# A change to a kernel

A Trainium2 kernel in raw Bass. Each change is traced through the code before it is run; then its result is given, and at the end why.

## The inputs

From the reference program:

~~~python
D_MODEL = 1024
BATCH = 1
SEQ = 256
DEPTH = 2
GRID_W = 64
CTX_LEN = 256
HEAD_DIM = 64
ROPE_BASE = 10000.0
EPS = 1e-6
NEG_INF = -1e30
ATTN_SCALE = HEAD_DIM ** -0.5
Q_BLOCK = 128
CHUNK = 128
A_GROUPS = 4
A_GROUP_DIM = 128
A_WIDTH = A_GROUPS * A_GROUP_DIM
B_HEADS = 4
B_QK_WIDTH = 2 * B_HEADS * HEAD_DIM
B_V_DIM = 2 * HEAD_DIM
B_V_WIDTH = B_HEADS * B_V_DIM
KV_START = 2 * A_WIDTH + B_QK_WIDTH
EVEN_IN = 2 * A_WIDTH + 2 * B_QK_WIDTH + B_V_WIDTH
EVEN_OUT = A_WIDTH + B_V_WIDTH
C_HEADS = 16
C_KV_HEADS = 4
C_GROUP = C_HEADS // C_KV_HEADS
WINDOW = 128
C_Q_WIDTH = C_HEADS * HEAD_DIM
C_KV_WIDTH = C_KV_HEADS * HEAD_DIM
C_IN = C_Q_WIDTH + 2 * C_KV_WIDTH
FFN_HIDDEN = ((8 * D_MODEL + 3 * 256 - 1) // (3 * 256)) * 256
N_EVEN = (DEPTH + 1) // 2
N_ODD = DEPTH // 2
CHUNK_2 = 64
SWA_HEADS = 8
SWA_KV_HEADS = 2
SWA_GROUP = SWA_HEADS // SWA_KV_HEADS
SWA_WINDOW = 128
SWA_WIN_CHUNKS = (SWA_WINDOW + CHUNK_2 - 1) // CHUNK_2
RWKV_HEADS = 4
RWKV_W_RANK = 64
def setup_inputs(seed=0):
    out = dict(first_inputs(seed))
    for name, value in second_inputs(seed + 1).items():
        if name != "x":
            out[name + "_2"] = value
    return out
def setup_inputs(seed=0):
    import zlib
    import numpy as np
    out = dict(_drawn_inputs(seed))
    spreads = {}
    factors = {'norm1_g': 4.962,
     'norm2_g': 4.889,
     'sgu_b': 2.839,
     'diff_lq1': 8.0,
     'diff_lk1': 2.965,
     'diff_lq2': 2.913,
     'diff_subln_g': 6.918,
     'odd_sink': 8.0,
     'swa_sinks_2': 8.0,
     'rwkv_w_up_2': 4.546,
     'rwkv_a0_2': 8.0,
     'rwkv_k_k_2': 6.424,
     'rwkv_k_a_2': 4.824,
     'rwkv_gn_g_2': 5.117,
     'rwkv_gn_b_2': 8.0,
     'gate_bias_2': 4.828,
     'router_b_2': 5.618}
    for name, (base, spread) in spreads.items():
        noise = np.random.default_rng([zlib.crc32(name.encode()), seed]).standard_normal(out[name].shape)
        drawn = base * np.exp(spread * noise) if base else spread * noise
        out[name] = __import__('jax').numpy.asarray(drawn.astype(out[name].dtype))
    for name, factor in factors.items():
        out[name] = (out[name] * factor).astype(out[name].dtype)
    return out
~~~

## The kernel

This version passes the check below. Parts that the changes do not touch are left out, as marked.

~~~python
from contextlib import ExitStack
from itertools import product
import numpy as np
import concourse.bass as bass
from concourse import mybir
F32 = mybir.dt.float32
F32R = mybir.dt.float32r
U32 = mybir.dt.uint32
ALU = mybir.AluOpType
ACT = mybir.ActivationFunctionType
AX_X = mybir.AxisListType.X
P = 128
D = 1024
KD = D // P
T = 256
# ... lines 16 to 33 left out
CHUNK = 4
RING = 11
SPLIT = 6
AHEAD = 4
# ... lines 38 to 41 left out
BR_K = (4, 2, 2, 2)
UNITS_FFN = 2 * FH + KD
ALPHA = 4.0 ** 0.25
SCR = 23040
NARROW = 32
C_SWA, C_RWKV, C_FOX, C_DSA, C_GATE = 0, 768, 1792, 2564, 3272
# ... lines 48 to 52 left out
for _l in range(2):
# ... lines 54 to 62 left out
    at, out = 0, {}
# ... lines 64 to 67 left out
PO, NPAR = offsets(PARAM_COLS)
CO, NCON = offsets(CONST_COLS)
# ... lines 70 to 105 left out
    low = (r // 2 == c64 // 2) & (r > c64)
    high = (r // 2 == c64 // 2) & (r < c64)
# ... lines 108 to 118 left out
ADA_BATCHES = ((0, 4), (4, 8), (8, 12), (12, 16), (16, 20), (20, 24))
# ... lines 120 to 122 left out
PAIRS = [(i, j) for i in (0, 2, 3, 1) for j in range(KD)]
# ... lines 124 to 131 left out
def mixer_fill():
    order = []
    def gate(n):
        order.append(("gate", n))
    def branch(n):
# ... lines 137 to 156 left out
    branch(KD)
    assert sum(n for kind, n in order if kind == "gate") == len(PAIRS) * KD
    assert sum(n for kind, n in order if kind == "branch") == len(PAIRS)
# ... lines 160 to 165 stand in the diff
    def tiles(name, idx, cols, k=KD, row=0, width=P):
        for c in cols:
            for kk in range(k):
                blocks.append((name, idx, row + kk * P, c, width))
    def group(cols):
        assert len(cols) == GROUP
        for kk in range(KD):
# ... lines 173 to 178 left out
        for kk in range(KD):
# ... lines 180 to 182 left out
        for kk in range(KD):
# ... lines 184 to 218 left out
    for l in range(2):
# ... lines 220 to 224 left out
        for kk in range(KD):
            blocks.append((w, (l,), kk * P, (C_DSA + 256, C_DSA + 640), 64))
        tiles(w, (l,), [C_FOX + 768], width=4)
        tiles(w, (l,), [C_SWA + 640])
# ... lines 229 to 245 stand in the diff
        if l == 0:
# ... lines 247 to 249 left out
        else:
            for e in range(EXPERTS):
                starts.append(len(blocks) // CHUNK)
                for q in range(UNITS):
                    for kk in range(KD):
                        for name in ("exp_w1_2", "exp_w3_2"):
                            for f in range(2 * q, min(2 * q + 2, FH)):
                                blocks.append((name, (0, e), kk * P, f * P, P))
                for half in range(2):
                    for f in range(FH):
# ... lines 260 to 266 stand in the diff
            return ctx.enter_context(nc.sbuf_tensor(name, [P, *shape], dt))
        def sem(name):
            return ctx.enter_context(nc.semaphore(name))
        with ExitStack() as streaming:
            ring = streaming.enter_context(nc.sbuf_tensor("ring", [P, RING, CHUNK * P], F32))
            WH = streaming.enter_context(nc.sbuf_tensor("WH", [P, SPLIT, CHUNK * P], F32R))
            WL = streaming.enter_context(nc.sbuf_tensor("WL", [P, SPLIT, CHUNK * P], F32R))
        with ExitStack() as weighing:
            weighing.enter_context(nc.sbuf_tensor("under_slots", [P, (RING + 2 * SPLIT) * CHUNK * P], F32))
            YEH = weighing.enter_context(nc.sbuf_tensor("YEH", [P, 2, D], F32R))
            YEL = weighing.enter_context(nc.sbuf_tensor("YEL", [P, 2, D], F32R))
        with ExitStack() as late:
            late.enter_context(nc.sbuf_tensor("under_late", [P, (RING + 2 * SPLIT) * CHUNK * P + KD * TT + NPAR + CO["rot"][0]], F32))
# ... lines 280 to 282 left out
        with ExitStack() as rounding:
            rounding.enter_context(nc.sbuf_tensor("under_rounded", [P, (RING + 2 * SPLIT) * CHUNK * P], F32))
            XR = rounding.enter_context(nc.sbuf_tensor("XR", [P, KD, TT], F32R))
        slots = sb("slots", RING + 2 * SPLIT, CHUNK * P)
        X = sb("X", KD, TT)
# ... lines 288 to 293 left out
        with ExitStack() as feed_forward:
            def ffb(name, *shape, dt=F32):
                return feed_forward.enter_context(nc.sbuf_tensor(name, [P, *shape], dt))
            AH, AL = ffb("AH", KD, TT, dt=F32R), ffb("AL", KD, TT, dt=F32R)
            HH, HL = ffb("HH", FH, TT, dt=F32R), ffb("HL", FH, TT, dt=F32R)
            SQ, RS = ffb("SQ", KD, TT), ffb("RS", TT)
            TMP = ffb("TMP", 2, TT)
        with ExitStack() as projecting:
            PH = projecting.enter_context(nc.sbuf_tensor("PH", [P, KD, TT], F32R))
            projecting.enter_context(nc.sbuf_tensor("gap0", [P, 4096], F32))
            CL = projecting.enter_context(nc.sbuf_tensor("CL", [P, KD, TT], F32R))
            CH1 = projecting.enter_context(nc.sbuf_tensor("CH1", [P, KD, T], F32R))
            PL = projecting.enter_context(nc.sbuf_tensor("PL", [P, KD, TT], F32R))
        with ExitStack() as routing:
            def rtb(name, *shape, dt=F32):
                return routing.enter_context(nc.sbuf_tensor(name, [P, *shape], dt))
# ... lines 310 to 323 left out
        with ExitStack() as ending:
            ending.enter_context(nc.sbuf_tensor("under_tokens", [P, 2 * KD * TT], F32))
# ... lines 326 to 328 left out
        AHN, ALN, HHN, HLN = narrow(AH), narrow(AL), narrow(HH), narrow(HL)
# ... lines 330 to 335 stand in the diff
        NORM, ADA = bank[6], bank[7]
        FIRST_NORM = bank[5]
        ROWS_EVEN, ROWS_ODD = bank[6], bank[7]
# ... lines 339 to 343 left out
        def pr(name, a=0, b=None):
            lo, hi = PO[name]
            return par[:, lo + a:(hi if b is None else lo + b)]
        def cn(name, a=0, b=None):
            lo, hi = CO[name]
# ... lines 349 to 399 left out
        CAT2 = A[:, :, :].rearrange("p a b -> p (a b)")[:, 0:2560].rearrange("p (a b) -> p a b", a=10)
# ... lines 401 to 454 left out
        w_loaded = [sem(f"w_loaded{i}") for i in range(RING)]
        w_taken, w_read = sem("w_taken"), sem("w_read")
# ... lines 457 to 461 left out
        a_lo = sem("a_lo")
        gemm_done, gemm_free = sem("gemm_done"), sem("gemm_free")
        w_hi, split_begun = sem("w_hi"), sem("split_begun")
# ... lines 465 to 470 left out
        n_sq, n_mm, n_root, n_x, n_a = sem("norm_sq"), sem("norm_mm"), sem("norm_root"), sem("norm_x"), sem("norm_a")
        n_mean, n_c, n_sum = sem("norm_mean"), sem("norm_centred"), sem("norm_sum")
        n_first = sem("norm_first_sum")
        n_out = sem("norm_written")
# ... lines 475 to 478 left out
        at_s, at_m, at_e, at_n = sem("att_scores"), sem("att_max"), sem("att_exp"), sem("att_normed")
# ... lines 480 to 482 left out
        ready = sem("ready")
# ... lines 484 to 505 left out
        def unit(q, k, nk, mask, sink, vals, dst, last=True, bias=None, half=None):
# ... lines 507 to 563 left out
            return slice(n * HD, (n + 1) * HD)
        def head_cols(m):
# ... lines 566 to 571 stand in the diff
                if whole(n):
                    sp.wait_ge(w_read, read_count(n) + 1)
                else:
                    sp.wait_ge(w_taken, split_index(n) + 1)
            first_par, first_con = slice(0, FIRST_PAR), slice(0, FIRST_CON)
            sp.dma_start(par[:, first_par], params[:, first_par]).then_inc(cond_in, 16)
            for s in range(RING):
                sp.dma_start(ring[:, s, :], stream[s]).then_inc(w_loaded[s], 16)
                if s == 0:
                    sp.dma_start(con[:, first_con], consts[:, first_con]).then_inc(first_in, 16)
                if s == 7:
                    sp.dma_start(X[:, :, :], xin).then_inc(x_in, 16)
# ... lines 584 to 599 left out
            for p in range(TILE_PAIRS * EXPERTS):
# ... lines 601 to 621 left out
                sp.dma_start(pair(p), experts[bass.ds(which[ROUNDS[k][0]] * TILE_PAIRS + r, 1)]).then_inc(pair_loaded[p % PAIR_SLOTS], 16)
# ... lines 623 to 626 left out
                    sp.dma_start(out[t, :, cols], ZO[:, t, cols]).then_inc(out_done, 16)
# ... lines 628 to 634 stand in the diff
                    pe.wait_ge(w_loaded[slot], 16 * (n // CHUNK // RING + 1))
                    st["free"] += 1
                return ring[:, slot, c * P:(c + 1) * P]
            def read_signal(ins):
                if st["free"]:
                    ins.then_inc(w_read, st["free"])
                    st["free"] = 0
            def mm(o, l, r, start, stop, end=False):
                ins = pe.matmul(o, l, r, start=start, stop=stop)
                if end:
                    ins.then_inc(gemm_done, 1)
                else:
                    read_signal(ins)
# ... lines 648 to 653 stand in the diff
                return bank[u % BANKS]
            def tile(rhs, k, tt, m=P):
                b = unit_begin()
                for kk in range(k):
                    w = weight(st["n"])
                    mm(b[0:m, 0:tt], w[:, 0:m], rhs(kk), kk == 0, kk == k - 1, kk == k - 1)
                    st["n"] += 1
            def split_tile(o, hi, lo, k, fresh=False, hidden=False):
                for kk in range(k):
                    if fresh:
                        pe.wait_ge(a_lo, st["alo"] + kk + 1)
# ... lines 665 to 671 left out
                    wh, wl = (W[:, s % SPLIT, c][:, 0:o.shape[0]] for W in (WH, WL))
# ... lines 673 to 680 left out
            def split_group(tts, hi, lo, fresh=True):
                units = [unit_begin()[:, 0:tt] for tt in tts]
                for kk in range(KD):
# ... lines 684 to 687 left out
                    for t, (o, tt) in enumerate(zip(units, tts)):
                        wh, wl = (W[:, s % SPLIT, t * P:(t + 1) * P] for W in (WH, WL))
# ... lines 690 to 720 left out
            def early_tile(ni, o, width, last):
                for kk in range(KD):
# ... lines 723 to 727 left out
                    wh, wl = (W[:, s % SPLIT, c] for W in (WH, WL))
                    hi, lo = EARLY_HI[:, kk, 0:width], early_lo_of(ni)[:, kk, 0:width]
# ... lines 730 to 739 left out
            def norm_step(ni, kk):
# ... lines 741 to 753 left out
                if kk == back_at:
                    for t in range(T // P):
                        pe.wait_ge(n_spread, spread_before(ni) + t + 1)
# ... lines 757 to 767 stand in the diff
            def out_projection(high, low, tt, ni):
                split_group((tt,) * GROUP, lambda kk, n: high[:, kk, 0:n], lambda kk, n: low[:, kk, 0:n])
                st["alo"] += KD
                for j in range(GROUP, KD):
# ... lines 772 to 778 stand in the diff
                    first = at == 0
                    if first:
                        pe.wait_ge(w_taken, s + 1)
                    wh, wl = (W[:, s % SPLIT, at:at + n * P] for W in (WH, WL))
                    for t, o in enumerate(units):
                        tok = slice(t * P, (t + 1) * P)
                        ins = pe.matmul(o, hi[:, kk, tok], wh, start=kk == 0, stop=False)
                        if first and t == 0:
                            ins.then_inc(split_begun, 1)
# ... lines 788 to 793 left out
            def skip_to_chunk():
                st["n"] += -st["n"] % CHUNK
            def whole_end():
                st["free"] += 1
            def ada_quad(rows, g, h):
                lo, hi = next(b for b in ADA_BATCHES if b[0] <= g < b[1])
# ... lines 800 to 812 left out
            def ada_turn(row):
                b = st["ada"]
                lo, hi = ADA_BATCHES[b]
# ... lines 816 to 866 left out
            def attention(us, kind, early, late=None):
                pairs, per = len(us) // 2, 2 if kind == "odd" else 1
# ... lines 869 to 885 left out
                            ins.then_inc(at_s, 1)
# ... lines 887 to 892 stand in the diff
                            if p >= 2:
# ... lines 894 to 931 left out
            def ready_wait():
                st["ready"] += 1
                pe.wait_ge(ready, st["ready"])
            def gates(n):
                for _ in range(n):
                    g, kk = divmod(st["gate"], KD)
# ... lines 938 to 953 stand in the diff
                ins = pe.matmul(o, hi, WHE[:, s, at:at + w], start=start, stop=False)
# ... lines 955 to 958 left out
            def dispatch():
                pe.wait_ge(gemm_free, st["u"])
                pe.wait_ge(route_tables, 2)
# ... lines 962 to 968 stand in the diff
                    for c in range(4):
                        ins = pe.transpose(bank[2 + 2 * t + dh][:, c * P:(c + 1) * P], X[:, 4 * dh + c, t * P:(t + 1) * P], ident)
# ... lines 971 to 987 left out
            def gather(g, n):
                first, count = GATHERS[g]
                b, blocks = gathered_bank(g, n), 4 // count
# ... lines 991 to 1269 left out
            whole_end()
# ... lines 1271 to 1276 stand in the diff
                projection(T, m=4, apart=True)
                split_tok_tiles(2, 1, apart=True)
                split_tok_tiles(2, 1, apart=True)
# ... lines 1280 to 1419 left out
                gates(TAIL_GATES[1])
                ready_wait()
                dup_unit(cn("blk64"), YS[:, :, :].rearrange("p a b -> p (a b)"), 512)
# ... lines 1423 to 1429 stand in the diff
                    ffn(2, T, 6, early=5)
                else:
                    skip_to_chunk()
                    experts()
        @block.scalar
        def _(act):
            st = dict(u=0, a=0, t=0, g=0, tmp=0, c=0, h=0, ada=0, p=0, pair=0, early=0)
            def f(o, i, fn, **kw):
                return nc.scalar.activation(o, i, fn, **kw)
            def copy_rows(rows, row):
                act.wait_ge(ada_row, st["ada"] + 1)
                f(row[:, :], rows[:, :], ACT.Copy).then_inc(ada_copied, 1)
# ... lines 1442 to 1456 left out
            def early_norm(ni, high, bias, eps, begin, limits):
                after = limits[-1]
                f(small(160, 1), pr("eps6"), ACT.Sqrt)
                for j in range(KD):
                    high_to(limits[min(j + 1, KD - 1)])
                    act.wait_ge(gemm_free, begin + j + 1)
                    if j == 0 and early_shift(ni) is not None:
                        f(EARLY_HI[:, :, SHIFT_COL], early_shift(ni), ACT.Copy)
                        f(EARLY_HI[:, :, GAIN_COL], early_gain(ni), ACT.Copy)
                    if ni < 5:
                        f(SQ[:, j, 0:T], X[:, j, 0:T], ACT.Square).then_inc(n_sq, 1)
                    f(EARLY_HI[:, j, 0:T], X[:, j, 0:T], ACT.Copy, scale=early_gain(ni)[:, j:j + 1]).then_inc(early_hi, 1)
                high_to(after + 2)
                if ni < 5:
                    norm_root(ni, T, eps)
                else:
                    high_to(after + 3)
                    for j in range(KD):
                        act.wait_ge(n_c, KD * (ni - 5) + j + 1)
                        f(SQ[:, j, 0:T], X[:, j, 0:T], ACT.Square).then_inc(n_sq, 1)
                    high_to(after + 6)
                    norm_root(ni, T, eps)
# ... lines 1479 to 1497 stand in the diff
                    f(token_root[:, 0:tt // P], NORM[:, 0:tt // P], ACT.Sqrt, bias=eps).then_inc(n_root, 1)
                    return
                f(RS[:, 0:tt], (NORM if ni else FIRST_NORM)[:, 0:tt], ACT.Sqrt, bias=eps).then_inc(n_root, 1)
            def norm_written(ni, tt, high, bias):
                if high is not None:
                    for j in range(KD):
                        act.wait_ge(n_x, KD * ni + j + 1)
# ... lines 1505 to 1513 left out
            def x_written(ni, bias):
                for j in range(KD):
                    act.wait_ge(n_x, KD * ni + j + 1)
                    f(X[:, j, 0:T], SQ[:, j, 0:T], ACT.Identity, bias=bias(j, 0)).then_inc(n_out, 1)
            def attention(us, kind, gates_at=None):
                pairs, per = len(us) // 2, 2 if kind == "odd" else 1
# ... lines 1520 to 1584 left out
            def diff_sqrt(n):
                h, cols = diff_part(n)
                act.wait_ge(diff_mean, n + 1)
                f(SQM[:, 4 + h, cols], DIFF(n), ACT.Sqrt, bias=pr("eps6")).then_inc(diff_root, 1)
            def diff_high(n):
                h, cols = diff_part(n)
                act.wait_ge(diff_normed, n + 1)
                f(PH[:, 4 + h, cols], CAT0[:, 4 + h, cols], ACT.Copy).then_inc(a_hi, 1)
            def gates(l, n):
                for p in range(st["p"], st["p"] + n):
                    i, j = PAIRS[p]
                    g = l * len(PAIRS) + p
                    act.wait_ge(gate_mm, g + 1)
                    if slot_before(p) is not None and slot_before(p) >= 0:
# ... lines 1599 to 1607 stand in the diff
                        act.wait_ge(split_begun, s - SPLIT + 2)
                    f(WH[:, s % SPLIT, :], ring[:, c % RING, :], ACT.Copy).then_inc(w_hi, 1)
                    st["c"] += 1
# ... lines 1611 to 1750 left out
            tail = ffn(0, 2, TT)
# ... lines 1752 to 1758 left out
            for j in range(KD):
                act.wait_ge(at_out, 16 + 2 * (j + 1))
                f(CH1[:, j, :], CAT1[:, j, :], ACT.Copy).then_inc(a_hi, 1)
# ... lines 1762 to 1770 stand in the diff
                act.wait_ge(fox_e, l + 1)
                f(FC[0:4, 3, :], FC[0:4, 3, :], ACT.Ln, bias=1.0).then_inc(fox_ln, 1)
# ... lines 1773 to 1796 left out
                for j in range(KD):
                    act.wait_ge(gate_used, l * len(PAIRS) + len(PAIRS) - KD + j + 1)
                    f(PLN[:, j, 0:T], ACC[:, j, :], ACT.Copy, scale=0.5).then_inc(a_hi, 1)
# ... lines 1800 to 1807 left out
                if l == 0:
                    st["u"] = UB[l]["ffn"]
                    tail = ffn(4, 2, T, between, early=True)
# ... lines 1811 to 1826 stand in the diff
            def free(ins):
# ... lines 1828 to 1844 left out
            def norm(ni, tt, gain, shift, high, low, gains_of=None, between=None):
# ... lines 1846 to 1850 left out
                if 0 < ni < 5:
# ... lines 1852 to 1855 left out
                    root = NORM
                else:
                    link(V.reciprocal(RS[:, 0:tt], RS[:, 0:tt]))
                    root = RS
# ... lines 1860 to 1863 left out
                dst = X if shift is None else SQ
                lows = 0
                for j in range(KD + 1):
# ... lines 1867 to 1876 left out
                    upto = j + 1 if between is not None and j < AHEAD else j
# ... lines 1878 to 1889 left out
            def early_norm(ni, gain, shift, high, low, after, dsts, finals=None):
                u0 = st["u"]
                low_to(after + 2)
                sums = RS[:, 0:T] if ni < 5 else RS[:, T:2 * T]
                if ni >= 5:
                    dve.wait_ge(n_mean, ni - 4)
                    for j in range(KD):
                        V.tensor_tensor(X[:, j, 0:T], X[:, j, 0:T], MEAN[:, 0:T], ALU.subtract).then_inc(n_c, 1)
                    low_to(after + 3)
                    for j in range(1, KD):
                        dve.wait_ge(n_sq, KD * ni + j + 1)
                        if j > 1:
                            dve.wait_ge(n_square_sum, (KD - 1) * (ni - 5) + j - 1)
                        V.tensor_tensor(sums, SQ[:, 0, 0:T] if j == 1 else sums, SQ[:, j, 0:T],
                                        ALU.add).then_inc(n_square_sum, 1)
                    low_to(after + 6)
                dve.wait_ge(n_root, ni + 1)
                link(V.reciprocal(token_root[:, 0:T // P], token_root[:, 0:T // P]))
                for t in range(T // P):
                    V.tensor_scalar(sums[:, t * P:(t + 1) * P], ident, token_root[:, t:t + 1], float(D),
                                    ALU.mult, ALU.mult).then_inc(n_spread, 1)
                if ni < 5:
                    low_to(after + 4)
                dve.wait_ge(n_back, ni)
                root = RS[:, T:2 * T] if ni < 5 else RS[:, 0:T]
# ... lines 1915 to 1923 stand in the diff
                    if j % 2 == 0:
                        early_kept(ni, u0, j // 2, dsts[j // 2:j // 2 + 1])
# ... lines 1926 to 1932 stand in the diff
                    ins.then_inc(a_lo, 1)
                low_to(after + 14)
                early_centred(ni, u0, 0, dsts, finals)
            def early_low(ni, j):
# ... lines 1937 to 1942 left out
                V.scalar_tensor_tensor(early_lo_of(ni)[:, j, 0:T], X[:, j, 0:T], early_gain(ni)[:, j:j + 1],
                                       EARLY_HI[:, j, 0:T].bitcast(F32), ALU.mult, ALU.subtract).then_inc(early_lo, 1)
            def early_kept(ni, u0, n0, dsts):
                root = RS[:, T:2 * T] if ni < 5 else RS[:, 0:T]
# ... lines 1947 to 1974 left out
            def projections(k, outs, limit, ni=None, tt=T, taken=0):
                end, done = PROJ_START[k] + taken, 0
                st["c"] = max(st["c"], end)
                for d, chunks, put in outs:
                    end += chunks
                    low_to(min(PROJ_START[k] + limit, end + AHEAD))
                    b = take()[0:d.shape[0], 0:d.shape[1]]
                    free(V.tensor_copy(d, b) if put is None else put(d, b))
                    if ni is not None:
                        done += 1
                        summed(ni, tt, done - 2, st["u"] - 1)
                        if ni in EARLY and done < KD:
                            early_low(ni, done - 2)
                if ni is not None:
                    summed(ni, tt, KD - 1, st["u"])
                    if ni in EARLY:
                        early_low(ni, KD - 2)
                        early_low(ni, KD - 1)
# ... lines 1993 to 1997 left out
            def grouped(j):
                return KD if j == 0 else 0 if j < GROUP else 2
# ... lines 2000 to 2019 left out
            def attention(us, kind):
                diff, pairs = kind == "even", len(us) // 2
# ... lines 2022 to 2037 left out
                def copy_out(p):
# ... lines 2039 to 2044 stand in the diff
                            V.tensor_tensor(CL[:, 0:4, :], CAT0[:, 0:4, :], PH[:, 0:4, :].bitcast(F32),
                                            ALU.subtract).then_inc(a_lo, 4)
# ... lines 2047 to 2066 left out
                    if s:
                        normalise(s - 1)
# ... lines 2069 to 2074 stand in the diff
                st["g"] += pairs
            def branches(l, n):
                for p in range(st["p"], st["p"] + n):
                    i, j = PAIRS[p]
                    b, kept = take()[:, 0:T], gate_slot(p)
                    dve.wait_ge(gate_kept, l * len(PAIRS) + p + 1)
# ... lines 2081 to 2355 left out
            def residual_parts(j, b, tt, gate):
                for s in range(tt // T):
                    cols = slice(s * T, (s + 1) * T)
                    if gate is None:
                        ins = V.tensor_tensor(X[:, j, cols], X[:, j, cols], b[:, cols], ALU.add)
                    elif gate is ALPHA:
                        ins = V.scalar_tensor_tensor(X[:, j, cols], X[:, j, cols], ALPHA, b[:, cols], ALU.mult, ALU.add)
                    else:
# ... lines 2364 to 2369 stand in the diff
                src = ADA[:, at + 2 * lo:at + 2 * hi].rearrange("p (j s) -> p j s", s=2)
                bias = pr(f"ada_b{l}", lo, hi).unsqueeze(2).broadcast_to([P, hi - lo, 2])
                link(V.tensor_tensor(mod[:, l, lo:hi, :], src, bias, ALU.add))
# ... lines 2373 to 2486 left out
            early_norm(3, lambda j, s: modg[:, 3, j, s:s + 1], lambda j, s: mod[:, 1, 24 + j, s:s + 1], AHN, ALN,
# ... lines 2488 to 2494 stand in the diff
                tiles_ += [x[:, j, :] for x in (FQ, FK, DQ, DQI) for j in range(2)] + [DKI[:, 0, :]]
# ... lines 2496 to 2685 left out
                link(V.tensor_tensor(YC, YC, BON, ALU.add))
# ... lines 2687 to 2692 stand in the diff
                    branches(l, 1)
                    if j >= 2:
                        merged_low(l, j - 2)
# ... lines 2696 to 2705 stand in the diff
                    early_norm(5, lambda j, s: pr("ln1g_0", j, j + 1), lambda j, s: pr("ln1b_0", j, j + 1), AHN, ALN,
                               FFN_START[4] + AHEAD, early_hidden_tiles(range(2)))
# ... lines 2708 to 2710 left out
                if l == 0:
                    ffn(4, 2, T, 6, None, first=ALPHA, early=5)
                    settled()
# ... lines 2714 to 2720 stand in the diff
    u = 20 + 8 + 4 + KD + 2 * UNITS_FFN
# ... lines 2722 to 2747 left out
def down_chunks(j):
# ... lines 2749 to 2764 stand in the diff
TURNED_AT = {5: 0, 9: 1, 13: 2, 17: 3, 21: 4}
# ... lines 2766 to 2773 left out
    return sum(tiles_of(n) for n in range(k))
# ... lines 2775 to 2814 left out
    at = TILE_PAIRS * rounds.index(k)
# ... lines 2816 to 2824 left out
    return gathered_units(g) - (4 if g else 0)
# ... lines 2826 to 2833 stand in the diff
    a = {k: np.asarray(v) for k, v in inputs.items()}
    plan = stream_plan()[0]
    chunks = len(plan) // CHUNK
    stream = np.zeros((chunks, P, CHUNK * P), np.float32)
    for n, blk in enumerate(plan):
# ... lines 2839 to 2842 left out
        dst = stream[n // CHUNK, :, (n % CHUNK) * P:(n % CHUNK + 1) * P]
# ... lines 2844 to 2852 left out
    def put(name, v):
        lo, hi = PO[name]
# ... lines 2855 to 2875 left out
    for l in range(2):
# ... lines 2877 to 2884 left out
        lo, hi = PO[f"fbias_{l}"]
# ... lines 2886 to 2889 left out
    rows = np.stack([a["ln_g_2"][1, 1], a["ln_b_2"][1, 1]])[None]
# ... lines 2891 to 2897 stand in the diff
    r = run(nc, [arrays], core_ids=[0])
    y = r.results[0]["out"]
    return np.ascontiguousarray(y.reshape(1, T, D))
~~~

## The check

Each version is built for the chip and then run in the instruction-level simulator with its race detector on. The run must end, and the outputs must be finite and agree with the reference within bounds. A version can fail by a data race, a semaphore race, a deadlock, NaN or inf, wrong values, a read of memory that it has not written, or a refusal by the build. The simulator fills memory that was never written with NaN and refuses most reads of bytes that still belong to an earlier tile.

## Change 1, to the kernel above

~~~diff
--- before.py
+++ after.py
@@ -160,6 +160,7 @@
     return order
 def stream_plan():
     blocks, starts, projections = [], [], []
+    gate_chunks_of, branch_chunks_of = [], []
     def pad():
         while len(blocks) % CHUNK:
             blocks.append(None)
@@ -229,17 +230,25 @@
         for kk in range(KD):
             blocks.append((w, (l,), kk * P, (C_DSA + 320, C_DSA + 704), (64, 4)))
         wide(w, (l,), C_FOX + 512, 2)
-        gates = [(i, j, kk) for i, j in PAIRS for kk in range(KD)]
-        branches = list(PAIRS)
+        gate_blocks = [(w, (l,), kk * P, C_GATE + i * D + j * P, P) for i, j in PAIRS for kk in range(KD)]
+        branch_blocks = [("w_branch_2", (l,), (sum(BR_K[:i]) + kk) * P, j * P, P) for i, j in PAIRS for kk in range(BR_K[i])]
+        branch_blocks += [None] * (-len(branch_blocks) % CHUNK)
+        gate_at, branch_at, pair = 0, 0, 0
+        gate_chunks_of.append([])
+        branch_chunks_of.append([])
         for kind, n in mixer_fill():
-            if kind == "gate":
-                for i, j, kk in gates[:n]:
-                    blocks.append((w, (l,), kk * P, C_GATE + i * D + j * P, P))
-                gates = gates[n:]
-            else:
-                for i, j in branches[:n]:
-                    tiles("w_branch_2", (l,), [j * P], BR_K[i], sum(BR_K[:i]) * P)
-                branches = branches[n:]
+            for _ in range(n if kind == "gate" else sum(BR_K[i] for i, j in PAIRS[pair:pair + n])):
+                if kind == "gate":
+                    if gate_at % CHUNK == 0:
+                        gate_chunks_of[l].append(len(blocks) // CHUNK)
+                        blocks += gate_blocks[gate_at:gate_at + CHUNK]
+                    gate_at += 1
+                else:
+                    if branch_at % CHUNK == 0:
+                        branch_chunks_of[l].append(len(blocks) // CHUNK)
+                        blocks += branch_blocks[branch_at:branch_at + CHUNK]
+                    branch_at += 1
+            pair += n if kind == "branch" else 0
         pad()
         projections.append(len(blocks) // CHUNK)
         outward("w_out_2", (l,))
@@ -260,7 +269,7 @@
                         for c in range(KD // 2):
                             blocks.append(("exp_w2_2", (0, e), f * P, half * 512 + c * P, P))
     pad()
-    return blocks, starts, projections
+    return blocks, starts, projections, gate_chunks_of, branch_chunks_of
 def build(nc, stream, experts, params, consts, xin, final_rows, out):
     with ExitStack() as ctx:
         def sb(name, *shape, dt=F32):
@@ -330,6 +339,8 @@
         PHN, PLN, CLN = narrow(PH), narrow(PL), narrow(CL)
         EARLY_HI, EARLY_LO = (buffer[:, :, NARROW:NARROW + T + 2] for buffer in (AH, AL))
         SHIFT_COL, GAIN_COL = T, T + 1
+        XL = sb("XL", KD, T, dt=F32R)
+        XRN = XR[:, :, 0:T]
         A = sb("A", KD, TT)
         S = sb("S", SCR)
         bank = [ctx.enter_context(nc.psum_tensor(f"bank{i}", [P, 512], F32)) for i in range(8)]
@@ -566,6 +577,7 @@
             h = 2 * (m % 2) + m // 4
             return slice(h * 64, (h + 1) * 64)
         block = ctx.enter_context(nc.Block())
+        unit_blocks, step_blocks = [], []
         @block.sync
         def _(sp):
             def slot_left(n):
@@ -628,7 +640,7 @@
             sp.wait_ge(out_done, 16 * 4)
         @block.tensor
         def _(pe):
-            st = dict(n=0, u=0, a=0, t=0, g=0, s=0, h=0, ada=0, p=0, alo=0, free=0, ready=0, gate=0)
+            st = dict(layer=0, branch=0, n=0, u=0, a=0, t=0, g=0, s=0, h=0, ada=0, p=0, alo=0, free=0, ready=0, gate=0)
             def weight(n):
                 slot, c = (n // CHUNK) % RING, n % CHUNK
                 if c == 0:
@@ -648,6 +660,7 @@
                 return ins
             def unit_begin():
                 u = st["u"]
+                unit_blocks.append(st["gate"])
                 if u >= BANKS:
                     pe.wait_ge(gemm_free, u - BANKS + 1)
                 st["u"] += 1
@@ -757,11 +770,11 @@
                         ins = pe.matmul(NORM[:, t * P:(t + 1) * P], cn("mean_d"), sums[:, t * P:(t + 1) * P], start=True, stop=True)
                     ins.then_inc(n_back, 1)
             def projection_group(*tts, apart=False):
-                hi, lo = (PHN, PLN) if apart else (PH, PL)
+                hi, lo = (XRN, XL) if apart else (PH, PL)
                 split_group(tts, lambda kk, tt: hi[:, kk, 0:tt], lambda kk, tt: lo[:, kk, 0:tt])
                 st["alo"] += KD
             def projection(tt, m=P, fresh=False, apart=False):
-                hi, lo = (PHN, PLN) if apart else (PH, PL)
+                hi, lo = (XRN, XL) if apart else (PH, PL)
                 split_tile(unit_begin()[0:m, 0:tt], lambda kk: hi[:, kk, 0:tt], lambda kk: lo[:, kk, 0:tt], KD, fresh)
                 if fresh:
                     st["alo"] += KD
@@ -772,7 +785,7 @@
                     split_tile(unit_begin()[:, 0:tt], lambda kk: high[:, kk, 0:tt], lambda kk: low[:, kk, 0:tt], KD)
                 norm_end(ni, tt)
             def split_tok_tiles(tiles, n, apart=False):
-                hi, lo = (PHN, PLN) if apart else (PH, PL)
+                hi, lo = (XRN, XL) if apart else (PH, PL)
                 units = [unit_begin()[:, 0:n * P] for _ in range(tiles)]
                 for kk in range(KD):
                     at, s = st["n"] % CHUNK * P, st["s"]
@@ -887,6 +900,8 @@
                 scores(0)
                 for p in range(pairs + 2):
                     early(p)
+                    if kind == "second":
+                        step_blocks.append(st["gate"])
                     if 1 <= p <= pairs:
                         if kind != "odd":
                             pe.wait_ge(at_n, a0 + 2 * p)
@@ -938,16 +953,27 @@
                     if kk == 0 and g >= 2:
                         pe.wait_ge(gate_kept, g - 1)
                     o = bank[6 + g % 2][:, 0:T]
-                    ins = pe.matmul(o, weight(st["n"]), X[:, kk, 0:T], start=kk == 0, stop=kk == KD - 1)
+                    k, at = divmod(st["gate"], CHUNK)
+                    c = split_index(gate_chunk(k))
+                    wh, wl = (W[:, c % SPLIT, at * P:(at + 1) * P] for W in (WH, WL))
+                    if at == 0:
+                        pe.wait_ge(w_taken, c + 1)
+                    ins = pe.matmul(o, wh, XRN[:, kk, :], start=kk == 0, stop=False)
+                    if at == 0:
+                        ins.then_inc(split_begun, 1)
+                    read_signal(pe.matmul(o, wh, XL[:, kk, :], start=False, stop=False))
+                    ins = pe.matmul(o, wl, XRN[:, kk, :], start=False, stop=kk == KD - 1)
                     if kk == KD - 1:
                         ins.then_inc(gate_mm, 1)
-                    else:
-                        read_signal(ins)
-                    st["n"] += 1
                     st["gate"] += 1
             def branches(n):
                 for i, j in PAIRS[st["p"]:st["p"] + n]:
-                    tile(lambda kk: CAT2[:, sum(BR_K[:i]) + kk, :], BR_K[i], T)
+                    b = unit_begin()
+                    for kk in range(BR_K[i]):
+                        k, at = divmod(st["branch"], CHUNK)
+                        w = weight(BRANCH_CHUNKS[st["layer"]][k] * CHUNK + at)
+                        mm(b[:, 0:T], w, CAT2[:, sum(BR_K[:i]) + kk, :], kk == 0, kk == BR_K[i] - 1, kk == BR_K[i] - 1)
+                        st["branch"] += 1
                 st["p"] += n
             def passes(p, at, w, o, hi, lo, start, stop, begins):
                 s = split_pair(p) % PAIR_SPLIT
@@ -962,7 +988,7 @@
                 pe.matmul(bank[5][:, 0:P], ONES[:, :], BEFORE[:, :], start=True, stop=True).then_inc(slot_mm, 1)
                 rw = pr("router_w").rearrange("p (k e) -> p k e", k=KD)
                 for kk in range(KD):
-                    pe.wait_ge(n_out, 2 * KD + kk + 1)
+                    pe.wait_ge(n_out, KD + kk + 1)
                     ins = pe.matmul(bank[6][0:EXPERTS, 0:T], rw[:, kk, :], X[:, kk, 0:T], start=kk == 0, stop=kk == KD - 1)
                 ins.then_inc(router_mm, 1)
                 def turn_x(t, dh):
@@ -1271,6 +1297,7 @@
             out_projection(CH1, CLN, T, 3)
             ffn(2, T, 4, early=3)
             for l in range(2):
+                st["layer"], st["branch"] = l, 0
                 early_group(4 + 2 * l)
                 for j in range(EARLY_TILES, 22):
                     projection(T, fresh=j == EARLY_TILES, apart=True)
@@ -1423,7 +1450,7 @@
                 gates(TAIL_GATES[2])
                 ready_wait()
                 branches(KD)
-                skip_to_chunk()
+                st["n"], st["s"] = PROJ_START[5 + 2 * l] * CHUNK, split_index(PROJ_START[5 + 2 * l])
                 whole_end()
                 out_projection(PLN, CLN, T, 5 + 2 * l)
                 if l == 0:
@@ -1479,19 +1506,17 @@
                 high_to(after + 9)
                 for j in range(KD):
                     act.wait_ge(n_x, KD * ni + j + 1)
-                    if j < KD - 1:
+                    if ni in (3, 5) and j < KD - 1:
                         act.wait_ge(early_used, (KD - 1) * (ni - EARLY[0]) + j + 1)
-                    else:
+                    elif ni in (3, 5):
                         act.wait_ge(gemm_done, begin + KD + EARLY_TILES)
                     if bias is None:
-                        f(high[:, j, 0:T], X[:, j, 0:T], ACT.Copy).then_inc(n_a, 1)
+                        f(high[:, j, 0:T], SQ[:, j, 0:T], ACT.Copy).then_inc(n_a, 1)
                     else:
                         f(high[:, j, 0:T], SQ[:, j, 0:T], ACT.Identity, bias=bias(j, 0)).then_inc(n_a, 1)
                     if j % 2:
                         high_to(after + 10 + j // 2)
                 high_to(after + 14)
-                if ni >= 6:
-                    x_written(ni, bias)
             def norm_root(ni, tt, eps):
                 act.wait_ge(n_mm, ni + 1)
                 if early_root(ni):
@@ -1599,9 +1624,15 @@
                         act.wait_ge(gate_used, l * len(PAIRS) + slot_before(p) + 1)
                     f(gate_slot(p), bank[6 + g % 2][:, 0:T], ACT.Tanh, scale=0.5,
                       bias=pr(f"gate_b_{l}", i * KD + j, i * KD + j + 1)).then_inc(gate_kept, 1)
+                    gate_high(l, 2 * (p + 1) + SPLIT - 1)
                 st["p"] += n
+            def gate_high(l, k):
+                high_to(GATE_CHUNKS[l][min(k, len(GATE_CHUNKS[l])) - 1] + 1)
             def high_to(upto):
                 while st["c"] < min(upto, CHUNKS):
+                    if whole(st["c"]):
+                        st["c"] += 1
+                        continue
                     c, s = st["c"], split_index(st["c"])
                     act.wait_ge(w_loaded[c % RING], 16 * (c // RING + 1))
                     if s >= SPLIT:
@@ -1762,9 +1793,10 @@
             early_norm(3, AHN, norm_sh(1, 1), pr("eps6"), begin=st["u"], limits=project_limits(3))
             st["u"] += KD
             tail = ffn(2, 2, T, early=True)
-            early_norm(4, PHN, None, pr("eps6"), **tail)
+            early_norm(4, XRN, None, pr("eps6"), **tail)
             for l in range(2):
                 high_to(PROJ_START[4 + 2 * l] + IN_CHUNKS)
+                gate_high(l, SPLIT - 1)
                 SINK = lambda h: pr(f"sinks_{l}", h, h + 1)
                 act.wait_ge(fox_pre, l + 1)
                 f(FC[0:4, 3, :], FC[0:4, 2, :], ACT.Exp).then_inc(fox_e, 1)
@@ -1811,16 +1843,27 @@
                 else:
                     experts()
                     return
-                early_norm(6, PHN, lambda j, s: pr("ln2b_0", j, j + 1), pr("eps5"), **tail)
+                early_norm(6, XRN, lambda j, s: pr("ln2b_0", j, j + 1), pr("eps5"), **tail)
         @block.vector
         def _(dve):
             V = nc.vector
-            st = dict(u=0, a=0, g=0, tmp=0, chain=0, c=0, h=0, p=0, pair=0)
+            st = dict(u=0, a=0, g=0, tmp=0, chain=0, c=0, h=0, p=0, pair=0, gate=0, step=0)
             def link(ins):
                 st["chain"] += 1
                 ins.then_inc(dve_chain, 1)
                 dve.wait_ge(dve_chain, st["chain"])
+            def gate_low(blocks, begun):
+                upto = min(-(-blocks // CHUNK), -(-begun // CHUNK) + SPLIT - 2)
+                while st["gate"] < upto:
+                    c = gate_chunk(st["gate"])
+                    s = split_index(c)
+                    dve.wait_ge(w_hi, s + 1)
+                    V.tensor_tensor(WL[:, s % SPLIT, :], ring[:, c % RING, :], WH[:, s % SPLIT, :].bitcast(F32),
+                                    ALU.subtract).then_inc(w_taken, 1)
+                    st["gate"] += 1
             def take():
+                u = st["u"]
+                gate_low(unit_blocks[min(u + 1, len(unit_blocks) - 1)], unit_blocks[u])
                 dve.wait_ge(gemm_done, st["u"] + 1)
                 st["u"] += 1
                 return bank[(st["u"] - 1) % BANKS]
@@ -1915,9 +1958,8 @@
                 link(V.tensor_copy(root, NORM[:, 0:T]))
                 if ni >= 5:
                     V.scalar_tensor_tensor(RS[:, T:2 * T], MEAN[:, 0:T], -1.0, root, ALU.mult, ALU.mult)
-                dst = X if shift is None else SQ
                 for j in range(KD):
-                    V.scalar_tensor_tensor(dst[:, j, 0:T], X[:, j, 0:T], gain(j, 0), root, ALU.mult, ALU.mult).then_inc(n_x, 1)
+                    V.scalar_tensor_tensor(SQ[:, j, 0:T], X[:, j, 0:T], gain(j, 0), root, ALU.mult, ALU.mult).then_inc(n_x, 1)
                     if j % 2:
                         low_to(after + 5 + j // 2 if ni < 5 else after + 7 + j // 4)
                 for j in range(KD):
@@ -1926,7 +1968,7 @@
                     low_to(after + 9 + j // 2)
                     dve.wait_ge(n_a, KD * ni + j + 1)
                     if shift is None:
-                        ins = V.tensor_tensor(low[:, j, 0:T], X[:, j, 0:T], high[:, j, 0:T].bitcast(F32), ALU.subtract)
+                        ins = V.tensor_tensor(low[:, j, 0:T], SQ[:, j, 0:T], high[:, j, 0:T].bitcast(F32), ALU.subtract)
                     else:
                         ins = V.scalar_tensor_tensor(low[:, j, 0:T], SQ[:, j, 0:T], shift(j, 0),
                                                      high[:, j, 0:T].bitcast(F32), ALU.add, ALU.subtract)
@@ -2039,6 +2081,9 @@
                     dve.wait_ge(at_o, g0 + p + 1)
                     V.tensor_copy(us[2 * p + 1]["dst"], pv_bank(kind)[:, 0:P]).then_inc(at_out, 1)
                 for s in range(len(us)):
+                    if kind == "second" and s % 2 == 0:
+                        at = st["step"] + s // 2
+                        gate_low(step_blocks[at + 1], step_blocks[at])
                     if diff:
                         if s == 6:
                             dve.wait_ge(a_hi, 1)
@@ -2069,6 +2114,9 @@
                     if s >= 5 and s % 2:
                         copy_out((s - 5) // 2)
                 normalise(len(us) - 1)
+                if kind == "second":
+                    gate_low(step_blocks[st["step"] + pairs + 1], step_blocks[st["step"] + pairs])
+                    st["step"] += pairs + 2
                 copy_out(pairs - 2)
                 copy_out(pairs - 1)
                 st["a"] += len(us)
@@ -2364,6 +2412,9 @@
                         ins = V.scalar_tensor_tensor(X[:, j, cols], b[:, cols], gate(j, s), X[:, j, cols],
                                                      ALU.mult, ALU.add)
                 return ins
+            def residual_joined(j, b):
+                link(V.scalar_tensor_tensor(X[:, j, 0:T], XRN[:, j, :].bitcast(F32), ALPHA, b, ALU.mult, ALU.add))
+                return V.scalar_tensor_tensor(X[:, j, 0:T], XL[:, j, :].bitcast(F32), ALPHA, X[:, j, 0:T], ALU.mult, ALU.add)
             def modulation(l, lo, hi):
                 n = 2 * (hi - lo)
                 at = ada_col(12 * l)
@@ -2488,7 +2539,7 @@
                        FFN_START[2] + AHEAD, early_hidden_tiles(range(2)))
             ffn(2, 2, T, 4, lambda j, s: mod[:, 1, 40 + j, s:s + 1], early=3)
             settled()
-            early_norm(4, lambda j, s: pr("final_g", j, j + 1), None, PHN, PLN, PROJ_START[4] + AHEAD,
+            early_norm(4, lambda j, s: pr("final_g", j, j + 1), None, XRN, XL, PROJ_START[4] + AHEAD,
                        [SQ_[:, j, :] for j in range(GROUP)])
             for l in range(2):
                 tiles_ = [SQ_[:, j, :] for j in range(4)] + [SK[:, 0, :]] + [RP[:, j, :] for j in range(8)]
@@ -2687,6 +2738,7 @@
                 link(V.tensor_tensor(CAT2[:, 4:6, :], YC, GV, ALU.mult))
                 go()
                 assert st["u"] == UB[l]["merge"], (st["u"], UB)
+                gate_low(len(PAIRS) * KD * (l + 1), len(PAIRS) * KD * (l + 1))
                 st["c"] = PROJ_START[5 + 2 * l]
                 for j in range(KD):
                     low_to(PROJ_START[5 + 2 * l] + j // 2 + 1)
@@ -2696,10 +2748,9 @@
                 for j in (KD - 2, KD - 1):
                     merged_low(l, j)
                 if l:
-                    dve.wait_ge(n_out, 2 * KD)
                     V.tensor_scalar(BEFORE[:, :], cn("causal", 0, P), NEG / 2, None, ALU.is_lt).then_inc(route_tables, 1)
                     V.memset(ONES[:, :], 1.0).then_inc(route_tables, 1)
-                projections(5 + 2 * l, [(X[:, j, 0:T], grouped(j), lambda d, b, j=j: residual_parts(j, b, T, ALPHA))
+                projections(5 + 2 * l, [(X[:, j, 0:T], grouped(j), lambda d, b, j=j: residual_joined(j, b))
                                         for j in range(KD)], 16 + AHEAD, 5 + 2 * l, T)
                 settled()
                 if l == 0:
@@ -2714,7 +2765,7 @@
                 else:
                     experts()
                     return
-                early_norm(6, lambda j, s: pr("ln2g_0", j, j + 1), lambda j, s: pr("ln2b_0", j, j + 1), PHN, PLN,
+                early_norm(6, lambda j, s: pr("ln2g_0", j, j + 1), lambda j, s: pr("ln2b_0", j, j + 1), XRN, XL,
                            PROJ_START[6] + AHEAD, early_hidden_tiles(range(2)), [SQ_[:, j, :] for j in range(GROUP)])
 IDLE = {1: (4, 1, 5), 2: (4, 1, 5), 7: (2, 1, 4)}
 def _unit_bases():
@@ -2749,16 +2800,17 @@
     return gate_chunks(FH) - 2 + -(-FH * (j + 1) // CHUNK)
 UB = _unit_bases()
 PART_CHUNKS = down_chunks(KD - 1)
-FFN_START, PROJ_START = stream_plan()[1:]
+FFN_START, PROJ_START, GATE_CHUNKS, BRANCH_CHUNKS = stream_plan()[1:]
 FIRST_EXPERT = FFN_START[6]
 CHUNKS = FIRST_EXPERT
 IN_CHUNKS = 54
-WHOLE = [(0, PROJ_START[0]), (PROJ_START[0] + 40, PROJ_START[1]), (PROJ_START[2] + 24, PROJ_START[3])]
-WHOLE += [(PROJ_START[4 + 2 * _l] + IN_CHUNKS, PROJ_START[5 + 2 * _l]) for _l in range(2)]
+WHOLE = [list(range(lo, hi)) for lo, hi in ((0, PROJ_START[0]), (PROJ_START[0] + 40, PROJ_START[1]),
+                                            (PROJ_START[2] + 24, PROJ_START[3]))] + BRANCH_CHUNKS
+WHOLE_SET = {c for w in WHOLE for c in w}
 def whole(c):
-    return any(lo <= c < hi for lo, hi in WHOLE)
+    return c in WHOLE_SET
 def read_count(c):
-    return sum(min(c + 1, hi) - lo + (c >= hi) for lo, hi in WHOLE if lo <= c)
+    return sum(sum(n <= c for n in w) + (c > w[-1]) for w in WHOLE if w[0] <= c)
 HALF_STEPS = {3: range(0, 4), 7: range(4, 8), 11: range(8, 12), 15: range(12, 16), 19: range(16, 20), 21: (20, 21),
               24: (22, 23, 24), 27: (25, 26, 27), 30: (28, 29, 30), 32: (31, 32)}
 UNIT_AT = {3: 0, 7: 1, 11: 2, 15: 3, 19: 4, 21: 5}
@@ -2826,8 +2878,10 @@
 def pair_slot(p):
     s = 2 * (p % PAIR_SLOTS)
     return s if s < RING - 1 else s + 1
+def gate_chunk(k):
+    return (GATE_CHUNKS[0] + GATE_CHUNKS[1])[k]
 def split_index(c):
-    return c - sum(hi - lo for lo, hi in WHOLE if lo < c)
+    return c - sum(n < c for n in WHOLE_SET)
 def kernel(**inputs):
     import concourse.bacc as bacc
     from concourse.bass_utils import run_bass_kernel_spmd as run
@@ -2891,7 +2945,7 @@
     experts = stream[FIRST_EXPERT:].reshape(-1, 2, P, CHUNK * P).transpose(0, 2, 1, 3).reshape(-1, P, 2 * CHUNK * P)
     arrays = {"stream": stream[:FIRST_EXPERT], "experts": np.ascontiguousarray(experts), "params": par, "consts": constants(), "xin": np.ascontiguousarray(xin),
               "final_rows": np.ascontiguousarray(np.broadcast_to(rows, (P, 2, D)))}
-    nc = bacc.Bacc("TRN2", target_bir_lowering=False, num_devices=1)
+    nc = bacc.Bacc("TRN2", target_bir_lowering=False, num_devices=1, dynamic_dma_scratch_size=8192)
     aps = [nc.dram_tensor(k, v.shape, F32, kind="ExternalInput").ap() for k, v in arrays.items()]
     out = nc.dram_tensor("out", (2, P, D), F32, kind="ExternalOutput").ap()
     build(nc, *aps, out)
~~~

### Trace

1. The diff in order, by what it touches.
- `stream_plan`: gate blocks and branch blocks go into separate whole chunks, whose positions are returned as two lists.
- Allocation: `XL` `[P, 8, 256]` F32R goes in before `A` and `S`; `XRN` is a view of `XR`.
- `unit_blocks` and `step_blocks` record `st["gate"]` on the tensor engine's trace.
- `projection*` and `split_tok_tiles` with `apart` read `XRN`/`XL` instead of `PHN`/`PLN`.
- Gates become three split passes over `WH`/`WL`; branches index `BRANCH_CHUNKS`.
- Dispatch waits for `n_out` at `KD + kk + 1`. `PROJ_START` replaces `skip_to_chunk`.
- Scalar `early_norm`: the `early_used` and `gemm_done` waits are kept only for ni 3 and 5; high is copied from `SQ`; `x_written` is removed for ni 6.
- `gate_high` and `gate_low` feed the split slots.
- Vector: `dst` is always `SQ`; `residual_joined` rebuilds the residual; one `n_out` wait is removed.
- `WHOLE`, `read_count` and `split_index` use lists of chunks. The DMA scratch becomes 8192.

2. Chunk bookkeeping. Each layer has 32 pairs, so 256 gate blocks and 64 gate chunks. Branch blocks number 8*(4+2+2+2) = 80, so 20 chunks with no padding. A chunk is emitted when its first block is needed, and both kinds append four blocks, so `len(blocks) // CHUNK` stays exact if the section starts aligned. Gate index 256 begins layer 1, and `(GATE_CHUNKS[0] + GATE_CHUNKS[1])[64]` is its first chunk. Branch index returns to 0 by `st["layer"], st["branch"] = l, 0`. These counts agree.

3. Release of ring slots. For a whole chunk, `read_count` counts the whole chunks up to it, plus one per finished region. `whole_end` stands after each layer's branches, and `c > w[-1]` supplies that extra one. `weight()` adds to `st["free"]` at c == 0, and the next non-end `mm` posts it. For BR_K = 2 the first matmul is not the end one, so the signal leaves. Gate chunks are split chunks and are released by `w_taken`. The counts are consistent.

4. Gate passes: is the slot order right? `gate_high` for pair p asks for chunk 2(p+1)+5 while `high_to` waits for `split_begun >= s - SPLIT + 2`. That is the start of chunk s-5, so chunk s-6 is finished by PE order. With `gate_high(l, 5)` first, six slots cover five chunks. After pair 0, k = 7: s = 6 relative needs chunk 1 begun, which happens inside pair 0. This closes. `gate_low` in `take` uses the blocks issued before the next unit, limited to begun + 4 chunks, so it cannot demand a high conversion far ahead.

5. Operand legality. `XRN` and `XL` are F32R in SBUF, `WH`/`WL` are F32R, and the output is 256 fp32 columns in bank 6 or 7, half a bank. Start is on kk 0 and stop on the final `wl` pass. Legal.

6. What does `XR` alias? It is allocated behind `under_rounded`, of `(RING + 2 * SPLIT) * CHUNK * P` floats, the size of `slots`; `X` follows `slots` with the same shape. So `XRN` is X in F32R. The vector engine reads X[j] into SQ[j], posts `n_x`, and only then does scalar overwrite X[j]. Low comes from SQ after `n_a`. `residual_joined` links its first write to the second read. `XRN`'s use closes for these accesses.

7. Is `n_out` consistent? ni 6 formerly gave one set of 8 through `x_written`; without it the wait falls from 2*KD to KD, which fits the hunk. The mixer's residual no longer needs X rewritten, because high plus low is the normed value.

8. Where does `XL` sit? The feed_forward and projecting stacks are opened and closed before it, so it begins at their base B. With TT = 512 (the code uses `RS[:, T:2 * T]`), AH is B+0..16384 and PH the same; gap0 is 16384..32768, CL 32768..49152, CH1 49152..57344, PL 57344..73728. Before, A was 0..16384 and S began at 16384. Now XL is 0..8192, A 8192..24576, and S begins at 24576. PH, CL, CH1 and PL did not move.

9. So every view of S shifts 8192 bytes against the projecting buffers. PL was at S floats 10240..14336 and is now at 8192..12288. CL was at 4096..8192 and is now at 2048..6144. Is the old position load-bearing? The first block projects EVEN_IN / 128 = 2560/128 = 20 tiles' worth of output for 512 tokens: 20*512 = 10240 floats, exactly the old room in S below PL. The S view definitions are left out, but the diff edits none of them and adds no spacer to `projecting`.

10. Follow it. The tensor engine's `projection` reads `PL[:, kk, 0:tt]` for every tile. Vector's `take` waits `gemm_done` for its own tile, and a copy then writes its destination. If the outputs fill S[0:10240], the tiles at floats 8192..10239 now fall on PL kk 0..3. Writing one of them while PE reads PL for a following tile has only `gemm_done` of the finished tile as its order. The skill's architecture overview treats engines as independent except for semaphores, so nothing orders that pair.

11. A second place of the same kind. `CL[:, 0:4, :] = CAT0[:, 0:4, :] - PH[:, 0:4, :]` shows that CAT0 is disjoint from PH, so it lies outside old A. gap0 is exactly 4096 floats, CAT0's size. If CAT0 is S[0:4096], its new bytes are 24576..40960 and CL[0:4], at 32768..40960, lands on CAT0[4:8], which scalar's `diff_high` reads. The definition is left out, so this stays probable.

12. A third place: XL against EARLY_HI. XL[j] at bytes 1024j lies inside AH[j // 2]; EARLY_HI is AH columns 32..289. For ni 4 the `early_used` waits are gone, and vector writes XL[0] after `n_a`. Part of the remaining order comes through `n_back`, issued at the left-out `back_at`. If it is 4 or more in the last early tile, kk 0..3 are already read; otherwise this may race too. Open.

13. Space: XL adds 8192 bytes and the scratch gives back 8192 of its 16 KiB. FH is 11 (33 expert steps in `HALF_STEPS`), so feed_forward ends at 100352, below S's end at 116736. The growth is neutral, and no refusal is indicated. The smaller carveout matters only for the Pool queue's descriptors; the printed bulk loads are on `sp`.

14. Weighing: chunk arithmetic, slot handshakes and the residual close. The allocation shift does not: fixed overlays now meet S views 8 KiB off, first in the earliest projection, where vector writes and PE reads share PL bytes. The race detector would meet that before the wrong values are compared. The S map is unseen, so doubt remains; the forecast is a data race.

Verdict before the run: it fails with a data race (chance of passing: 40 in 100).

### Result

The version failed with a data race.

~~~text
RaceCondition: Single-core race (core 0)
WRITE(CL) without proper synchronization with prior op READ(S) which is PE instruction #572, but this WRITE is only synchronized with PE instructions through #571.
Prior Instruction I-4928 :  PE Matmult wait:S[att_exp]>=4 out=[dt.float32@bank2_set:[[512, 128], [1, 256]]] in=[dt.float32@S_set+2304:[[23040, 64], [1, 256]], dt.float32@S_set+384:[[23040, 64], [1, 128]]] start_tensor_calc=True stop_tensor_calc=True tile_size=(64, 128) tile_position=(0, 0)  update:S[att_scores]++1
Current Instruction I-26499 : DVE TensorTensor out=[dt.float32r@CL_set:[[4096, 128], [1, 2048]]] in=[dt.float32@S_set+10240:[[23040, 128], [1, 2048]], dt.float32@PH_set:[[4096, 128], [1, 2048]]] op=AluOpType.subtract  update:S[a_lo]+=4
~~~

## Trying a fix

Steps 8 and 9 found it: `XL` moves S, so `CL[:, 0:4, :]` covers S floats 2048 to 4095. The PE read at S+2304, 256 columns, lies inside them; S+10240 is the current DVE write's own `CAT0` input, so step 11 guessed the wrong part of S.

~~~diff
--- before.py
+++ after.py
@@ -301,4 +301,5 @@
         modg = sb("modg", 4, KD, 2)
         idx8 = sb("idx8", 2, 8, dt=U32)
+        XL = sb("XL", KD, T, dt=F32R)
         with ExitStack() as feed_forward:
             def ffb(name, *shape, dt=F32):
@@ -340,5 +341,4 @@
         EARLY_HI, EARLY_LO = (buffer[:, :, NARROW:NARROW + T + 2] for buffer in (AH, AL))
         SHIFT_COL, GAIN_COL = T, T + 1
-        XL = sb("XL", KD, T, dt=F32R)
         XRN = XR[:, :, 0:T]
         A = sb("A", KD, TT)
~~~

With `XL` allocated below the common base, `feed_forward`, `projecting`, `routing`, `ending`, `A` and `S` move together: `CL` returns to S float 4096 and `PL` to 10240. `XL` also leaves `EARLY_HI`, closing step 12. S ends where it did in the failing version; `routing` rises 8192 bytes, which the smaller scratch should cover. Left-out `late` buffers could reach `XL`, and a gate handshake fault may be hidden, but passing is likelier. Chance of passing: 80 in 100.

The patched version deadlocked.

~~~text
DeadlockException: Deadlock detected!
simulate(): machine quiescent with 10 timeline(s) still parked — deadlock:
  Core 0: SP waits for PE, PE waits for DVE, DVE waits for ACT, ACT waits for SP.
  Core 0: SP is stuck at I-1327 (DMACopy, kernel.py:601): w_read (Sem112) is 203 and must be >= 204. PE I-11863 (Matmult, kernel.py:655) would add 1, but comes 59 instructions after I-11795, where PE is stuck; 33 more instructions would add to it.
  Core 0: PE is stuck at I-11795 (EventSemaphore, just before kernel.py:920): att_normed (Sem169) is 92 and must be >= 94. DVE I-29448 (TensorScalarPtr, kernel.py:2074) would add 1, but comes 1 instruction after I-29446, where DVE is stuck; 35 more instructions would add to it.
[cut]
~~~

### A second try, on top of the first

The first fault is gone; the deadlock it hid shows. SP needs `w_read` 204 and has 203. `slot_left` waits for `read_count(n) + 1`, so inside a region chunk n is freed only when the next whole chunk begins. The change put gate chunks between branch chunks. Of 34 adds left, likely 20 plus two ends belong to layer 1 and the region ends, so 8 chunks of layer 0 have begun: the eight four-block pairs, fully read. The ring has 11 slots; `gate_high` reaches five gate chunks past the finished pair, so ACT likely waits for a load behind that slot, DVE for ACT, PE for `att_normed`. `branches` must count a finished chunk at once, so that the next gate pass posts it; the total stays 21. The message is cut before ACT's line.

~~~diff
--- before.py
+++ after.py
@@ -973,6 +973,10 @@
                         k, at = divmod(st["branch"], CHUNK)
                         w = weight(BRANCH_CHUNKS[st["layer"]][k] * CHUNK + at)
+                        if at == 0 and k > 0:
+                            st["free"] -= 1
                         mm(b[:, 0:T], w, CAT2[:, sum(BR_K[:i]) + kk, :], kk == 0, kk == BR_K[i] - 1, kk == BR_K[i] - 1)
                         st["branch"] += 1
+                        if at == CHUNK - 1 and k + 1 < len(BRANCH_CHUNKS[st["layer"]]):
+                            st["free"] += 1
                 st["p"] += n
             def passes(p, at, w, o, hi, lo, start, stop, begins):
~~~

The first branch chunk still counts at its start, each later count moves from a start to the previous chunk's last block, and `whole_end` frees the last one. The next gate's `read_signal` comes after that read in PE order, so the slot cannot be overwritten early. A half-read chunk of two two-block pairs, with many gates between them, could still hold the ring, as `mixer_fill` is mostly left out; the odds stay moderate. Chance of passing: 57 in 100.

The patched version passed the check.

The pass bears out the move of `XL` and, run with it, the earlier count; the patched version was not run on a chip. Together they cure both faults and keep the gate passes split. That ACT waits for SP is in the message; the tally of eight begun chunks and which load ACT waits for rest partly on left-out lines and remain guesses. The second try says that the change put gate chunks between branch chunks, but gate blocks stood between branch blocks before; what is new is that their chunks are split ones and no longer count in `w_read`. The patch gives up none of the change. A branch chunk left half read still keeps its slot until a matmul after its last block posts the count.

## Why change 1 failed

The rule for the race is that an overlay is safe only while its readers and writers are ordered. The Trainium skill's "Trainium Architecture — The Big Picture" says that engines are ordered only by semaphores and that unsynced access to the same memory is a real hazard, so a chip is exposed too. Before the change the read operand lay below `CL`, so no ordering was needed.

The deadlock has its own rule: a ring slot must be freeable without waiting for anything that needs a load behind that slot. Releasing a chunk at the start of the next whole chunk met it while the branch chunks stood in one run with the gate chunks, all of them whole. Once split gate chunks stood between them, the release of a finished chunk could lie beyond the ring's reach.

The trace in hindsight. Steps 8 and 9 decided the race: `S` moves 2048 floats against fixed overlays. The reported pair was not named.

Step 14's "first in the earliest projection" is wrong as to the report: it is `CL` against an attention-score read. Step 10's `PL` pair rested on unseen S views, and the message does not bear it out.

Step 11 named the right writing line but guessed "If CAT0 is S[0:4096]"; the message puts its first half at S 10240, old `PL`'s place, so the claimed landing on `CAT0[4:8]` fails.

Step 12's `XL` over `AH` stays unsettled for the failing version. The patched version places `XL` below the base that `feed_forward`, `projecting`, `A` and `S` share, so it has neither that overlap nor the shift.

Step 3 counted the releases but not when they come, and step 4's "This closes" and step 14's "slot handshakes" missed the ring. The deadlock behind the race shows that a matching total does not prove that each count arrives in time.

To carry over. When a buffer is inserted before others in a stack allocation that fixed overlays share, recompute each overlay's offset inside every later buffer, and check all readers and writers of the newly covered range for ordering. When a stream's order changes, or which of its chunks post a release, check for each slot when its release is posted, as well as how many releases there are.
